# A change to a kernel

A Trainium2 kernel in Tile. Each change is traced through the code before it is run; then its result is given, and at the end why.

## The inputs

From the reference program:

~~~python
D_MODEL = 1024
BATCH = 1
SEQ = 1024
DEPTH = 1
N_MEM = 256
D_MIX = D_MODEL
ML_HEADS = 4
ML_DH = D_MIX // 2 // ML_HEADS
ML_W = ML_HEADS * ML_DH
ML_CHUNK = 64
CONV_W = 4
FX_HEADS = 8
FX_DH = (D_MIX - ML_W) // FX_HEADS
FX_W = FX_HEADS * FX_DH
Q_BLOCK = 128
X_HEADS = 4
X_DH = D_MODEL // X_HEADS
D_FF = 4 * D_MODEL
EPS = 1e-6
IN_SIZES = (2 * ML_W, ML_W, ML_W, ML_HEADS, ML_HEADS, FX_W, FX_W, FX_W, FX_HEADS)
IN_COLS = 4 * ML_W + 2 * ML_HEADS + 3 * FX_W + FX_HEADS
kernel_name = "hymba_mlstm_fox_hybrid"
_drawn_inputs = setup_inputs
def setup_inputs(seed: int = 0) -> dict:
    key = jax.random.key(seed)
    ks = jax.random.split(key, 24)
    f32 = jnp.float32
    def w(k, shape, fan_in):
        return jax.random.normal(k, shape, f32) * (fan_in ** -0.5)
    def gain(k, shape):
        return 1.0 + 0.1 * jax.random.normal(k, shape, f32)
    def small(k, shape):
        return 0.01 * jax.random.normal(k, shape, f32)
    return {
        "x": jax.random.normal(ks[0], (BATCH, SEQ, D_MODEL), f32),
        "mem": jax.random.normal(ks[1], (BATCH, N_MEM, D_MODEL), f32),
        "ln1": gain(ks[2], (DEPTH, D_MODEL)),
        "w_in": w(ks[3], (DEPTH, D_MODEL, IN_COLS), D_MODEL),
        "ml_conv_w": w(ks[4], (DEPTH, CONV_W, 2 * ML_W), CONV_W),
        "ml_conv_b": small(ks[5], (DEPTH, 2 * ML_W)),
        "ml_b_i": small(ks[6], (DEPTH, ML_HEADS)),
        "ml_b_f": 3.0 + 0.1 * jax.random.normal(ks[7], (DEPTH, ML_HEADS), f32),
        "ml_norm": gain(ks[8], (DEPTH, ML_W)),
        "fx_b_f": 3.0 + 0.1 * jax.random.normal(ks[9], (DEPTH, FX_HEADS), f32),
        "w_out": w(ks[10], (DEPTH, D_MIX, D_MODEL), D_MIX),
        "ln_x": gain(ks[11], (DEPTH, D_MODEL)),
        "ln_mem": gain(ks[12], (DEPTH, D_MODEL)),
        "w_xq": w(ks[13], (DEPTH, D_MODEL, D_MODEL), D_MODEL),
        "w_xkv": w(ks[14], (DEPTH, D_MODEL, 2 * D_MODEL), D_MODEL),
        "w_xo": w(ks[15], (DEPTH, D_MODEL, D_MODEL), D_MODEL),
        "ln2": gain(ks[16], (DEPTH, D_MODEL)),
        "w_ff1": w(ks[17], (DEPTH, D_MODEL, D_FF), D_MODEL),
        "w_ff2": w(ks[18], (DEPTH, D_FF, D_MODEL), D_FF),
        "ln_f": gain(ks[19], (D_MODEL,)),
    }
def setup_inputs(seed=0):
    import zlib
    import numpy as np
    out = dict(_drawn_inputs(seed))
    spreads = {}
    factors = {'ml_conv_b': 8.0,
     'ml_b_i': 64.0,
     'ml_b_f': 30.192,
     'fx_b_f': 31.696,
     'ln_x': 5.23,
     'ln_mem': 3.704}
    for name, (base, spread) in spreads.items():
        noise = np.random.default_rng([zlib.crc32(name.encode()), seed]).standard_normal(out[name].shape)
        drawn = base * np.exp(spread * noise) if base else spread * noise
        out[name] = __import__('jax').numpy.asarray(drawn.astype(out[name].dtype))
    for name, factor in factors.items():
        out[name] = (out[name] * factor).astype(out[name].dtype)
    return out
~~~

## The kernel

This version passes the check below. Parts that the changes do not touch are left out, as marked.

~~~python
from contextlib import ExitStack, contextmanager
import numpy as np
import concourse.bass as bass
import concourse.tile as tile
from concourse import mybir
from concourse._compat import with_exitstack
F32 = mybir.dt.float32
F32R = mybir.dt.float32r
AF = mybir.ActivationFunctionType
ALU = mybir.AluOpType
PSUM = bass.MemoryType.PSUM
DRAM = bass.MemoryType.DRAM
COMPUTE = (mybir.EngineType.PE, mybir.EngineType.Activation, mybir.EngineType.DVE, mybir.EngineType.Pool)
P = 128
T = 1024
TH = 512
D = 1024
KT = D // P
# ... lines 19 to 22 left out
XH = 4
# ... lines 24 to 35 left out
def hybrid_layer(ctx: ExitStack, tc: tile.TileContext, a: dict, out: bass.AP):
    nc = tc.nc
    v, s, g = nc.vector, nc.scalar, nc.gpsimd
    pool = ctx.enter_context(tc.tile_pool(name="sb", bufs=1))
    psum = ctx.enter_context(tc.tile_pool(name="ps", bufs=1, space=PSUM))
    dram = ctx.enter_context(tc.tile_pool(name="dr", bufs=1, space=DRAM))
    count = [0]
    def name(tag):
        count[0] += 1
        return f"{tag}_{count[0]}"
    def sb(tag, shape, bufs, dt=F32):
        return pool.tile(shape, dt, tag=tag, name=name(tag), bufs=bufs)
    def act(dt=F32R):
        return sb("act", [P, 8, TH], 7, dt)
# ... lines 50 to 53 left out
    def w4(shape=(P, 1024), dt=F32):
        t = sb("w4", [P, 1024], 5, dt)[: shape[0]]
        return t.rearrange("p (a b) -> p a b", b=shape[2]) if len(shape) == 3 else t
    def z4():
        return sb("z4", [P, T + 3], 2)
    def w2(tag, n=512, dt=F32, p=P):
        return sb("r_" + tag, [P, 512], BUFS[tag], dt)[:p, :n]
    def col(tag, n=1, bufs=3):
        return sb("c_" + tag, [P, 8], bufs)[:, :n]
# ... lines 63 to 79 left out
    load = nc.sync.dma_start
# ... lines 81 to 120 left out
    def rotate(*tags):
        spare[tags] = spare.get(tags, -1) + 1
        return w2(tags[spare[tags] % len(tags)])
# ... lines 124 to 126 left out
    def weight_load(src, n=1024):
        raw = sb("wr", [P, 1024], 2)[:, :n]
        last_raw[:] = [load(raw, src)]
        return raw
    def weight_parts(raw):
        n = raw.shape[1]
        hi = sb("wh", [P, 1024], 3, F32R)[:, :n]
        lo = sb("wl", [P, 1024], 3, F32R)[:, :n]
# ... lines 135 to 168 left out
    def square_sum(acc, x, first, by=s, add=v, tag="c"):
        sq = acc if first else w2(tag)[:, : x.shape[-1]]
# ... lines 171 to 184 left out
    def to_row(dst, cols, n, at, bank=None):
# ... lines 186 to 193 left out
    def proj(w, x, tiles, kn=KT, order=None, into=None):
# ... lines 195 to 201 left out
    at = 0
# ... lines 203 to 205 left out
    kxd = dram.tile([XH, P, 2, 2, NM], F32, name="kxd")
    vxd = dram.tile([XH, P, 2, 2, NM], F32, name="vxd")
# ... lines 208 to 210 left out
    def mem_prepare():
        acc = w2("b")
        for i in range(KT // 2):
            if i == 2:
                yield
            raw = w2("f")
            load(raw.rearrange("p (k c) -> p k c", k=2), a["mem"][:, 2 * i : 2 * i + 2])
            square_sum(acc, raw, i == 0)
            hi = w2("p", dt=F32R)
# ... lines 220 to 244 left out
    raws = [sb("wr", [P, 1024], 2) for _ in range(2)]
    wg_raw = z4()[:, : KT * 16].rearrange("p (k c) -> p k c", k=KT)
    for k in range(KT):
        if k % 2 == 0:
            c = slice(k % 4 * 256, k % 4 * 256 + 512)
            load(raws[k // 4][:, c], a["w_mv"][0, k // 4, :, c])
# ... lines 251 to 258 left out
    ws = [(sb("wh", [P, 1024], 3, F32R), sb("wl", [P, 1024], 3, F32R)) for _ in range(2)] + [(w4(dt=F32R), z4()[:, :1024].bitcast(F32R))]
    ws = [both(w, lambda z: z[:, : n * WV].rearrange("p (k c) -> p k c", k=n)) for w, n in zip(ws, (3, 3, 2))]
    tiles = [[ps_tile(t)[:, :WV] for t in ts] for ts in (("mm", "tp", "m2", "tp"), ("sc", "sc", "sc"))]
    def cut_x(hf, k, n=1):
# ... lines 263 to 269 left out
    def cut_w(k):
        w = both(ws[k // 3], lambda z: z[:, k % 3, :256])
        split(*w, raws[k // 4][:, k % 4 * 256 : k % 4 * 256 + 256])
# ... lines 273 to 275 left out
    wide = [w4() for _ in range(3)]
# ... lines 277 to 281 left out
    small = w4()
# ... lines 283 to 346 left out
    on = w4((GW, T))
# ... lines 348 to 355 left out
        for hf in range(2):
# ... lines 357 to 360 left out
        for hf in range(2):
# ... lines 362 to 365 left out
        for hf in range(2):
# ... lines 367 to 377 left out
    def gate_cols():
# ... lines 379 to 383 left out
        cut = (w4(dt=F32R)[:GW], w4(dt=F32R)[:GW])
# ... lines 385 to 400 left out
    def conv_silu(n, hi, lo):
        w = weights(a["w_in"][n])
        z = z4()
        g.memset(z[:, 0:3], 0.0)
        for _, hf, ps in proj(w, h, 1):
            v.tensor_tensor(out=z[:, 3 + hf * TH : 3 + hf * TH + TH], in0=ps, in1=row[:, hf * TH : hf * TH + TH], op=ALU.mult)
        y = z4()[:, :T]
# ... lines 408 to 416 left out
    def carried(hd, y):
# ... lines 418 to 420 left out
        kw = w2("b")
# ... lines 422 to 426 left out
        kh, kl = w2("d", dt=F32R), w2("e", dt=F32R)
# ... lines 428 to 432 left out
        c32 = w2("c", P)
        s.activation(c32, ps[:, P : 2 * P], AF.Copy)
        v.tensor_tensor(out=c32, in0=ps[:, 0:P], in1=c32, op=ALU.add)
        c2 = w2("p", 2 * P, F32R)
# ... lines 437 to 441 left out
    def carry(hd, q, y, m1, c, n_):
        e = w2("c")
# ... lines 444 to 447 left out
        num, den = w2("f"), w2("b")
# ... lines 449 to 453 left out
    def ml_head(hd, q, k, og, num1, den1):
# ... lines 455 to 458 left out
        for hf in range(2):
            nmb = w2("a")
            load(nmb, rows[hd : hd + 1, hf * TH : hf * TH + TH].broadcast_to([P, TH]))
            num = ov_()
            acc = den1 if hf else w2("b")
            last = 4 * hf + 3
            for j in range(4 * hf, last + 1):
# ... lines 466 to 470 left out
                wt = acc if j == 0 else w2("c")
# ... lines 472 to 475 left out
                wh, wl = w2("d", dt=F32R), w2("e", dt=F32R)
# ... lines 477 to 481 left out
            sq = w2("c")
# ... lines 483 to 486 left out
            else:
                nsb = w2("f")
# ... lines 489 to 504 left out
        for hf in range(2):
            fb = w2("a")
# ... lines 507 to 515 left out
            yh, yl = w2("y", dt=F32R), y.bitcast(F32R)
# ... lines 517 to 520 left out
    def fx_project(which, n):
        w = weights(a["w_in"][12 + 4 * which + n])
        for _, hf, ps in proj(w, h, 1):
            lo = w2("p")
            v.scalar_tensor_tensor(out=lo, in0=ps, scalar=1.0 if which else FXD ** -0.5, in1=row[:, hf * TH : hf * TH + TH], op0=ALU.mult, op1=ALU.mult)
            hi = w2("p", dt=F32R)
# ... lines 527 to 535 left out
    def ml_project(hd):
        qk = quarters(F32R) if hd % 2 else [w4(dt=F32R) for _ in range(4)]
# ... lines 538 to 547 left out
        og = w4()
        for _, hf, ps in proj(weights(a["w_in"][8 + hd]), h, 1):
# ... lines 550 to 560 left out
    for hd in range(MLH):
# ... lines 562 to 566 left out
    for _ in range(2):
# ... lines 568 to 582 left out
    def fx_step():
        if coming:
            dst, src = coming.pop(0)
            load(dst.bitcast(F32), src)
    masks = []
    def mask():
        while masks:
            nc.tensor.matmul(masks.pop(0), identb, causal, start=False, stop=True)
# ... lines 591 to 626 left out
    class Values:
# ... lines 628 to 636 left out
        def cut(self):
            c = slice(self.d0 * P, TH)
            cut_turn[0] += 1
            if cut_turn[0] % 3:
                self.p = w2("d", dt=F32R), w2("e", dt=F32R)
            else:
                t = w4(dt=F32R)
# ... lines 644 to 654 left out
    def fx_close(hd, hf, ov):
        if hd % 2 == 0:
            om[hf] = w2("f")
        rng = slice(hd % 2 * FXD, hd % 2 * FXD + FXD)
        t = w2("c")
        s.activation(t[0:FXD], ov[FXD:], AF.Copy)
        v.tensor_tensor(out=om[hf][rng], in0=ov[0:FXD], in1=t[0:FXD], op=ALU.add)
    def fx_store(hd, hf):
        hi, lo = w2("y", dt=F32R), om[hf].bitcast(F32R)
# ... lines 664 to 667 left out
    def score_parts():
        for hd in range(FXH):
            for hf in range(2):
# ... lines 671 to 673 left out
                else:
                    t = [w4((P, 2, TH)) for _ in range(2)]
# ... lines 676 to 682 left out
    def fv_load(hd):
        t = w4((P, 8, P), F32R)
# ... lines 685 to 688 left out
        for hd in range(FXH):
# ... lines 690 to 697 left out
    x1d = dram.tile([2, P, KT, TH], F32, name="x1d")
    def mix_load(k0, k1, hf):
        t = act().rearrange("p (e k) c -> p e k c", e=2)
        for p_ in range(2):
            load(t[:, p_, : k1 - k0].bitcast(F32), mix[hf, p_, :, k0:k1])
        return [(t[:, 0, k], t[:, 1, k]) for k in range(k1 - k0)]
    def mix_tile(k, hf):
        t = z4()[:, :T].bitcast(F32R).rearrange("p (e c) -> p e c", e=2)
        for p_ in range(2):
# ... lines 707 to 750 left out
    def out_unit(hf, n):
# ... lines 752 to 761 left out
        def sink(x, ps):
            v.tensor_tensor(out=x, in0=ps, in1=x, op=ALU.add)
            load(x1d[hf, :, n], x)
        return [a["w_out_a"][n]], run
    units = []
    for n in range(XH):
        units += [key_unit(2 * n), value_unit(n), key_unit(2 * n + 1)]
    units += [out_unit(hf, n) for hf in range(2) for n in range(KT)]
    sources = [(u, src) for u, (srcs, _) in enumerate(units) for src in srcs]
    raws_, cuts_, halves = [], {}, [0]
    def raw_load():
        n = len(raws_)
        if n < len(sources):
            src = sources[n][1]
            raw = sb("wr", [P, 1024], 2)[:, : src.shape[-1]]
            last_raw[:] = [load(raw, src)]
            raws_.append(raw)
    def cut_half():
# ... lines 780 to 782 left out
        if e == 0:
            cuts_.setdefault(sources[n][0], []).append(tuple(sb(t, [P, 1024], 3, F32R)[:, :c] for t in ("wh", "wl")))
# ... lines 785 to 796 left out
    def filler():
        for u, (srcs, run) in enumerate(units):
            now[0] = u
            cut_for(u)
            yield from run(cuts_.pop(u))
# ... lines 802 to 806 left out
    def slot(values, until):
        with in_order():
# ... lines 809 to 811 left out
            while ended:
                fx_close(*ended[0])
                hd, hf, _ = ended.pop(0)
# ... lines 815 to 820 left out
            while adds and not closing and len(adds) >= (LAG if x else 1):
                y = adds.pop(0)
# ... lines 823 to 837 left out
            while exped:
                exped.pop(0).scale()
# ... lines 840 to 848 left out
            elif stores:
                fx_store(*stores.pop(0)[:2])
# ... lines 851 to 859 left out
            if until and n < len(sources) and (e or sum(u >= now[0] for u, _ in sources[:n]) < 3):
# ... lines 861 to 885 left out
    for step in fill:
        n, e = divmod(halves[0], 2)
        if n < len(sources) and (e or sum(u >= now[0] for u, _ in sources[:n]) < 3):
# ... lines 889 to 895 left out
    for hf in range(2):
        hi, lo = act(), act()
        acc = w2("b")
        def full_sink(n, hf, ps):
            t = rotate("p", "d", "e")
            with tc.issue_after(last_raw[0].ins):
                got = load(t, x1d[hf, :, n])
# ... lines 903 to 905 left out
            v.tensor_tensor(out=t, in0=ps, in1=t, op=ALU.add)
            done = load(x1d[hf, :, n], t)
            split(hi[:, n], lo[:, n], t, vec[:, VEC["ln_x"] + n :][:, 0:1])
            square_sum(acc, t, n == 0)
            if hf == 1 and n == KT - 3:
                mix_done.append(done)
            if hf and n == 2:
                rsqrt_sums(acc0, rcol[:, 0:4], 4)
            if hf and n == 4:
                row_second(0)
        def row_second(hf):
            at = slice(hf * TH, hf * TH + TH)
            to_row(row[:, at], rcol[:, 4 * hf : 4 * hf + 4], 4, rowd[2:3, at])
        out_proj(a["w_out_b"], mix_fx[hf], hf, full_sink)
        h2.append((hi, lo))
        acc0 = acc
    def cross_head(hd, hf):
        q = []
        for kk in range(2):
            t = [rotate(*tags).bitcast(F32R) for tags in ((("b",), ("c",)), (("p",), ("a", "y")))[kk]]
            for _, _, ps in proj(weights(a["w_xq"][2 * hd + kk]), h2, 1, order=[(hf, 0)], into=ps_tile(("mm", "m2")[kk])):
                split(*t, ps, 1.0 / 16.0)
            q.append(t)
        kx, vx = w4(dt=F32R), w4(dt=F32R)
        with tc.issue_after(mix_done[0].ins):
            load(kx.bitcast(F32), kxd[hd].rearrange("p e k c -> p (e k c)"))
            load(vx.bitcast(F32), vxd[hd].rearrange("p e m c -> p (e m c)"))
        kx, vx = (t.rearrange("p (e k c) -> p e k c", e=2, k=2) for t in (kx, vx))
        vx_parts = (vx[:, 0], vx[:, 1])
        pts = [(w2("d", dt=F32R), w2("e", dt=F32R)) for _ in range(2)]
        pr = (w4() if hf and hd == XH - 1 else z4()[:, :T]).rearrange("p (i c) -> p i c", i=4)
        den, rden, mxc = col("den", 4), col("rden", 4), col("mx", 4)
        sps = [sc().rearrange("p (i c) -> p i c", i=2) for _ in range(2)]
        for i in range(4):
            sp = sps[i // 2]
            for kk in range(2):
                mm3(sp[:, i % 2], both(q[kk], lambda z: z[:, i * P : (i + 1) * P]), (kx[:, 0, kk], kx[:, 1, kk]), kk == 0, kk == 1)
            if i % 2:
                v.tensor_reduce(out=mxc[:, i - 1 : i + 1], in_=sp, axis=mybir.AxisListType.X, op=ALU.max, negate=True)
                v.tensor_tensor(out=mxc[:, i - 1 : i + 1], in0=mxc[:, i - 1 : i + 1], in1=rcol[:, 4 * hf + i - 1 : 4 * hf + i + 1], op=ALU.mult)
        for i in range(4):
            s.activation(pr[:, i], sps[i // 2][:, i % 2], AF.Exp, bias=mxc[:, i : i + 1], scale=rcol[:, 4 * hf + i : 4 * hf + i + 1], accum_out=den[:, i : i + 1])
        v.reciprocal(rden, den)
        for i in range(4):
            g.tensor_scalar(out=pr[:, i], in0=pr[:, i], scalar1=rden[:, i : i + 1], scalar2=1.0, op0=ALU.mult, op1=ALU.mult)
        yield
        for m in range(2):
            ps = tp()
            for i in range(4):
                nc.tensor.transpose(ps[:, i * P : (i + 1) * P], pr[:, i, m * P : (m + 1) * P], ident)
            split(*pts[m], ps)
        for kk in range(2):
            n = 2 * hd + kk
            ov = ov_()
            for m in range(2):
                mm3(ov, both(vx_parts, lambda z: z[:, m, kk * P : (kk + 1) * P]), pts[m], m == 0, m == 1)
            o_sink(n, hf, ov)
    x2d = dram.tile([P, KT // 2, 2, 2, TH], F32, name="x2d")
    ys, free = [{}, {}], []
    def y_next(n, hf):
        if not free:
            i = len(ys[0]) + len(ys[1])
            if i < 10:
                x = w4()
                free.extend((x[:, :TH], x[:, TH:]))
            else:
                free.append(w2("def"[(i - 10) % 3]))
        ys[hf][n] = free.pop(0)
    NB = 8
    ORDER = ("11", "t1", "t3", "t2", "21", "t4", "22")
    right = [dram.tile([7, P, 2, 2, TH], F32, name=f"right{b}") for b in range(NB - 1)]
    plain = dram.tile([4, P, 2, 2, TH], F32, name="plain")
    cycle = ("sc", "mm", "tp", "sc", "m2", "tp", "sc", "ov")
    def bank():
        turn[0] += 1
        return ps_tile(cycle[turn[0] % 8])
    def sub(out_, x, y, by=v):
        by.tensor_tensor(out=out_, in0=x, in1=y, op=ALU.subtract)
    def h_tile():
        t = act()
# ... lines 986 to 993 stand in the diff
    todo = {2 * b + k: (b, k, 4 * b + k, 4 * b + 2 + k) for b in range(NB) for k in range(2)}
    todo.update({p_ - XP: (0, 0, 2 * p_, 2 * p_ + 1) for p_ in range(XP)})
    cuts = {}
    def left_up(p_, group):
        if group == 0:
            raws[p_] = raw_pair(p_, *todo[p_][2:])
        r1, r2 = raws[p_]
        x11, x12, x21, x22 = r1[:, :TH], r1[:, TH:], r2[:, :TH], r2[:, TH:]
        hi, lo = (sb(t, [P, 1024], 3, F32R) for t in ("wh", "wl"))
        if group < 2:
            split(hi, lo, (r1, r2)[group])
        else:
# ... lines 1006 to 1012 stand in the diff
            s3 = thirds[p_] = w2("e") if p_ > 1 else x11
            sub(s3, x11, x21, by)
            by.tensor_tensor(out=x21, in0=x21, in1=x22, op=ALU.add)
            sub(x22, x22, s3, by)
            sub(x12, x12, x22, by)
        for e in range(2):
            cuts[p_, ((1, 2), (5, 6), (3, 7))[group][e]] = both((hi, lo), lambda t: t[:, e * TH : e * TH + TH].rearrange("p (k c) -> p k c", k=4))
        if group == 2:
            del raws[p_]
    raws, thirds = {}, {}
    RIGHTS = {1: "11", 2: "21", 5: "t1", 6: "t2", 3: "22", 7: "t3", 4: "t4"}
    NP = 2 * NB
    both_of = lambda p_, order=RIGHTS: [(q_, i) for i in order for q_ in (p_, p_ + 1)]
    xo_jobs = [(p_, i) for p_ in (-4, -3) for i in (1, 2, 5)] + both_of(-XP, (6, 3, 7, 4)) + both_of(2 - XP, (1, 2, 5, 6, 7, 4, 3))
    jobs = xo_jobs + both_of(0)
    for p_ in range(2, NP - 1):
        jobs += [(p_, i) for i in (1, 5, 6, 2)] + ([(p_ - 1, 4)] if p_ > 2 else []) + [(p_, 3), (p_, 7)]
    jobs += [(NP - 1, 1), (NP - 1, 6), (NP - 2, 4)] + [(NP - 1, i) for i in (5, 7, 2, 3, 4)]
    GROUP = {1: 0, 2: 0, 5: 1, 6: 1, 7: 2, 3: 2}
    first = {}
    for at, (p_, i) in enumerate(jobs):
        if i in GROUP:
            first.setdefault((p_, GROUP[i]), at)
    prep = sorted(first, key=first.get)
    LEAD = 5
    def prepare(at):
        while prep and first[prep[0]] <= at + LEAD:
            left_up(*prep.pop(0))
    def cut_h(c, hf, ks=range(4)):
        k0 = 4 if c in ("21", "22", "t4") else 0
        for k in ks:
            ins = split(H[c][0][:, k], H[c][1][:, k], ys[hf][k0 + k])
        return ins
    O = {}
    od = {c: dram.tile([4, P, TH], F32, name="od_" + c) for c in ("11", "12", "21", "22", "t1", "t2")}
    def o_cut(c, k, x):
        if k == 0:
            O[c] = h_tile()
        split(O[c][0][:, k], O[c][1][:, k], x)
    def o_sink(n, hf, ov):
        k = n % 4
        o = w2("f")
        s.activation(o, ov, AF.Copy)
        load(od[f"{n // 4 + 1}{hf + 1}"][k], o)
# ... lines 1057 to 1071 stand in the diff
            load(t, od[of][k])
        return c, k, x, y
    def o_late_cut(c, k, x, y):
        sub(x, x, y, g)
        o_cut(c, k, x)
    accs = [w2("b") for _ in range(2)]
    inv = gcol.rearrange("p a b -> p (a b)")[:, :8]
    def norm_factors(hf):
        ps = bank()
        sum_cols(ps[:, 0:4], accs[hf], 4)
        c = slice(4 * hf, 4 * hf + 4)
        v.tensor_scalar(out=inv[:, c], in0=ps[:, 0:4], scalar1=1.0 / D, scalar2=EPS, op0=ALU.mult, op1=ALU.add)
        for _ in range(2):
            v.tensor_tensor(out=inv[:, c], in0=inv[:, c], in1=rcol[:, c], op=ALU.mult)
    summed = [0, 0]
    def x2_done(n, hf):
        t = ys[hf][n]
        load(x2d[:, n // 2, n % 2, hf], t)
        square_sum(accs[hf], t, summed[hf] == 0, add=g if summed[hf] % 2 else v, tag="p")
        summed[hf] += 1
        v.scalar_tensor_tensor(out=t, in0=t, scalar=vec[:, VEC["ln2"] + n : VEC["ln2"] + n + 1], in1=row[:, hf * TH : hf * TH + TH], op0=ALU.mult, op1=ALU.mult)
    xo_banks = ["mm", "m2", "sc", "sc", "sc", "tp", "mm", "m2", "tp", "ov", "sc", "sc"]
# ... lines 1094 to 1103 stand in the diff
            at_ = {1: "a", 2: "a", 5: "c", 3: "c", 6: "b", 7: "b", 4: "b"}[i]
            if i in (1, 5, 6):
                setattr(self, at_, ps_tile(xo_banks.pop(0)))
            ps = getattr(self, at_)
            for k in range(4):
                mm3(ps, both(l, lambda t: t[:, k]), both(r, lambda t: t[:, k]), i in (1, 5, 6) and k == 0, k == 3, True)
            if i == 1:
                p1 = w2("p")
                s.activation(p1, ps, AF.Copy)
                for n_, hf in ((n + 1, 1), (n, 1), (n + 1, 0)):
                    g.tensor_tensor(out=ys[hf][n_], in0=p1, in1=ys[hf][n_], op=ALU.add)
                return
            n_, hf = {2: (n, 0), 5: (n + 1, 1), 6: (n, 1), 3: (n, 1), 7: (n + 1, 1), 4: (n + 1, 0)}[i]
            y = ys[hf][n_]
            v.tensor_tensor(out=y, in0=ps, in1=y, op=ALU.add)
            if i not in (5, 6):
                x2_done(n_, hf)
    outs = {}
    def out_job(at):
        prepare(at)
        p_, i = jobs[at]
        if p_ not in outs:
            outs[p_] = OutPair(p_)
        outs[p_].run(i, cuts.pop((p_, i)))
    def second(k):
        sub(ys[0][k], ys[1][4 + k], ys[0][k], g)
        cut_h("t2", 0, (k,))
    def third(k):
        sub(ys[1][k], ys[1][4 + k], ys[1][k], g)
        cut_h("t3", 1, (k,))
# ... lines 1134 to 1142 stand in the diff
                for at in range(LAST):
                    out_job(at)
            for _ in steps:
                pass
            if hf == 0 and hd < 2:
                (row_second(1) if hd else rsqrt_sums(acc0, rcol[:, 4:8], 4))
    order_late = [(c, k) for c in ("t3", "t4") for k in range(4)]
    for at in range(LAST, NX):
        out_job(at)
        if 4 <= at < 12:
            o_late_cut(*o_late(*order_late[at - 4]))
        p_, i = jobs[at]
        if p_ == -1:
            if i == 1:
                H["11"] = h_tile()
                cut_h("11", 0)
            elif i == 2:
                H["t1"] = h_tile()
                for k in range(4):
                    sub(ys[0][k], ys[1][k], ys[0][k], g)
                    cut_h("t1", 0, (k,))
            elif i == 5:
                H["21"] = h_tile()
                cut_h("21", 0, (0, 2))
            elif i == 4:
                cut_h("21", 0, (1, 3))
    H.update({c: h_tile() for c in ("t2", "22", "t3", "t4")})
    rest = [lambda k=k: second(k) for k in range(4)] + [lambda k=k: cut_h("22", 1, (k,)) for k in range(4)] + [lambda k=k: third(k) for k in range(4)] + [lambda k=k: fourth(k) for k in range(4)]
    def squared(x, y):
        s.activation(x, y, AF.Relu)
        s.activation(x, x, AF.Square)
    unused = []
    class Pair:
        def __init__(self, p_):
            self.p_ = p_
            self.u, self.t = {}, {}
        def add(self, out_, ps, x):
            v.tensor_tensor(out=out_, in0=ps, in1=x, op=ALU.add)
        def run(self, i, l):
            r = H[RIGHTS[i]]
            at_ = {1: "a", 2: "a", 5: "c", 3: "c", 6: "b", 7: "b", 4: "b"}[i]
            if i in (1, 5, 6):
                setattr(self, at_, bank())
            ps = getattr(self, at_)
            for k in range(4):
                mm3(ps, both(l, lambda t: t[:, k]), both(r, lambda t: t[:, k]), i in (1, 5, 6) and k == 0, k == 3, True)
            u = self.u
            if i == 1:
                self.p1 = w2("p") if self.p_ > 1 else row[:, TH * (self.p_ % 2) :][:, :TH]
                s.activation(self.p1, ps, AF.Copy)
            elif i == 2:
                u["11"] = rotate("a", "y") if self.p_ > 1 else w2("p")
                squared(u["11"], ps)
            elif i == 5:
                if self.p_ == NP - 1:
                    u["22"] = unused.pop()
                else:
                    t = w4()
                    u["22"], self.t1 = t[:, :TH], t[:, TH:]
                    if self.p_ == NP - 2:
                        unused.append(self.t1)
                self.add(u["22"], ps, self.p1)
            elif i in (6, 3):
                if "12" not in u:
                    u["12"] = w2("f")
                    self.add(u["12"], ps, self.p1)
                else:
                    self.add(u["12"], ps, u["12"])
                    squared(u["12"], u["12"])
            elif i == 7:
                self.add(u["22"], ps, u["22"])
                squared(u["22"], u["22"])
            elif i == 4:
                u["21"] = self.p1
                self.add(u["21"], ps, u["21"])
                squared(u["21"], u["21"])
    def put(dst, x):
        hi = w2("d", dt=F32R)
        split(hi, x.bitcast(F32R), x)
        load(dst[0], hi.bitcast(F32))
        load(dst[1], x)
    def put_right(b, k, pair, last):
        u, t1, t = pair.u, pair.t1, pair.t
        u11, u12, u22 = (u[c] for c in ("11", "12", "22"))
        to = lambda c: [right[b][ORDER.index(c), :, p_, k] for p_ in range(2)]
        def one():
            sub(t1, u12, u11)
            load(to("11")[1], u11)
        def two():
            x = w4()
            t[2], t[4] = x[:, :TH], x[:, TH:]
            sub(t[2], u22, t1)
            sub(u12, u22, u12, g)
            load(to("t1")[1], t1)
        def four():
            sub(t[4], t[2], u["21"])
# ... lines 1239 to 1245 left out
    after = [None]
    def left(src):
        q = sb("wr", [P, 1024], 2)
        after[0] = load(q, src)
        q = q.rearrange("p (q c) -> p q c", q=4)
        q21, q11, q12, q22 = (q[:, i] for i in range(4))
        sums = z4()[:, :1024].rearrange("p (q c) -> p q c", q=4)
# ... lines 1253 to 1255 left out
        hq, lq = (w4(dt=F32R)[:, :768].rearrange("p (q c) -> p q c", q=3) for _ in range(2))
        split(hq, lq, q[:, 1:])
        hs, ls = (sb(t, [P, 1024], 3, F32R).rearrange("p (q c) -> p q c", q=4) for t in ("wh", "wl"))
# ... lines 1259 to 1262 left out
    held = []
    def stretch(n):
        x = x2d[:, n // 2, n % 2].rearrange("p h c -> p (h c)")
        if not held:
            held.append(w4())
            load(held[0], x)
        else:
            t = held.pop()
# ... lines 1271 to 1275 left out
    for at, (p_, i) in enumerate(jobs[NX:]):
        prepare(NX + at)
        for _ in range(2):
            if rest and at:
                rest.pop(0)()
        if at in (3, 6):
# ... lines 1282 to 1284 left out
        if at > 31 and at % 8 in (0, 7) and stretches:
            stretch(stretches[0])
            if at % 8 == 7:
                stretches.pop(0)
        if at == len(jobs) - NX - 3:
            lefts = left(a["w_ff2q"][0, 0])
        for _ in range(2 if len(later) > 5 else 1):
            if later:
                later.pop(0)()
        pair = pairs.setdefault(p_, Pair(p_))
        pair.run(i, cuts.pop((p_, i)))
# ... lines 1296 to 1316 left out
    def split_whole():
        while whole:
            hi, lo = whole.pop(0)
# ... lines 1320 to 1336 left out
        for i, hf in ((0, 1), (1, 0)):
            g.tensor_tensor(out=x[:, i, hf], in0=x[:, i, hf], in1=x[:, 1, 1], op=op)
    for at, (b, m) in enumerate(steps):
# ... lines 1340 to 1355 left out
        held = {}
        for i, of, y, op in ((1, 1, x22, ALU.add), (5, 5, x22, ALU.add), (7, 7, x22, ALU.add), (6, 6, x22, ALU.add), (2, 1, x11, ALU.add), (4, 5, x21, ALU.subtract), (3, 7, x12, ALU.subtract)):
# ... lines 1358 to 1373 left out
    def last_weights(i):
# ... lines 1375 to 1377 left out
        else:
            w[i] = w4(dt=F32R), w4(dt=F32R)
# ... lines 1380 to 1410 left out
    def part(at, hf, c0, c1):
# ... lines 1412 to 1414 left out
        acc = w2("b")
# ... lines 1416 to 1432 left out
    with in_order():
        part(1, 1, 0, 256)
        part(2, 1, 256, TH)
        for _ in ending:
# ... lines 1437 to 1485 left out
~~~

## The check

Each version is built for the chip and then run in the instruction-level simulator with its race detector on. The run must end, and the outputs must be finite and agree with the reference within bounds. A version can fail by a data race, a semaphore race, a deadlock, NaN or inf, wrong values, a read of memory that it has not written, or a refusal by the build. The simulator fills memory that was never written with NaN and refuses most reads of bytes that still belong to an earlier tile. Tile gives a tile its slot at its first write; tiles of one tag take their slots in the order in which the code first writes them, while other ready work may be reordered; a deadlock over slots is found when the kernel is built.

## Change 1, to the kernel above

~~~diff
--- before.py
+++ after.py
@@ -986,8 +986,9 @@
         return t[:, 0:4], t[:, 4:8]
     H = {}
     XP = XH
+    halves_of = lambda x: (x[:, :TH], x[:, TH:])
     def raw_pair(p_, n0, n1):
-        raws = [z4()[:, :1024] if p_ % 2 == 0 and p_ >= 0 or p_ % 2 and p_ < 0 else sb("wr", [P, 1024], 2) for _ in range(2)]
+        raws = [sb("wr", [P, 1024], 2) if p_ % 2 else z4()[:, :1024] for _ in range(2)]
         for raw, n in zip(raws, (n0, n1)):
             load(raw, a["w_ff1" if p_ >= 0 else "w_xo"][n])
         return raws
@@ -1006,7 +1007,7 @@
             for c, x in ((slice(0, TH), x12), (slice(TH, 2 * TH), thirds.pop(p_))):
                 split(hi[:, c], lo[:, c], x)
         if group == 0:
-            h22, l22 = (w2(t, dt=F32R) for t in ("bc" if p_ > 1 else "cc" if p_ % 2 else "ay"))
+            h22, l22 = halves_of(w4(dt=F32R)) if p_ == -XP else (w2(t, dt=F32R) for t in ("bc" if p_ > 1 else "cc" if p_ % 2 else "ay"))
             split(h22, l22, x22)
             cuts[p_, 4] = both((h22, l22), lambda t: t.rearrange("p (k c) -> p k c", k=4))
             by = g
@@ -1057,15 +1058,18 @@
         if hf == 0:
             o_cut("21" if n > 3 else "11", k, o)
             return
-        w = w4()
-        old, new = w[:, :TH], w[:, TH:]
-        load(old, od["t1" if n > 3 else "11"][k])
+        if k % 2 == 0:
+            olds[:] = halves_of(w4())
+            for e in range(2):
+                load(olds[e], od["t1" if n > 3 else "11"][k + e])
+        new = olds[k % 2]
         c = "t2" if n > 3 else "t1"
         if n > 3:
             o_cut("22", k, o)
-        sub(new, o, old)
+        sub(new, o, new)
         load(od[c][k], new)
         o_cut(c, k, new)
+    olds = []
     def o_late(c, k):
         x, y = w2("d"), w2("e")
         for t, of in ((x, {"t3": "22", "t4": "21"}[c]), (y, {"t3": "12", "t4": "t2"}[c])):
@@ -1094,10 +1098,9 @@
     class OutPair:
         def __init__(self, p_):
             self.n = todo[p_][2]
-            for n in (self.n, self.n + 1):
-                for hf in range(2):
-                    y_next(n, hf)
-                    load(ys[hf][n], x1d[hf, :, n])
+            for k, hf in ((0, 0), (1, 1), (0, 1), (1, 0)):
+                y_next(self.n + k, hf)
+                load(ys[hf][self.n + k], x1d[hf, :, self.n + k])
         def run(self, i, l):
             n = self.n
             r = O[RIGHTS[i]]
@@ -1134,9 +1137,11 @@
     def fourth(k):
         sub(ys[0][4 + k], ys[0][4 + k], ys[0][k], g)
         cut_h("t4", 0, (k,))
-    NX, LAST = len(xo_jobs), 4
+    NX, LAST = len(xo_jobs), 3
     for hf in range(2):
         for hd in range(XH):
+            if hf and hd == XH - 1:
+                left_up(*prep.pop(0))
             steps = cross_head(hd, hf)
             next(steps)
             if hf and hd == XH - 1:
~~~

### Trace

1. Hunks in order.
   - `raw_pair`: odd `p_` takes tag `wr` (2 slots) and even takes `z4` (2 slots). For negative `p_` the two are swapped. `halves_of` is new.
   - `left_up`, group 0: for `p_ == -4`, `h22, l22` become the halves of one `w4` tile (5 slots) instead of tags `a` and `y`.
   - `o_sink`, `hf == 1`: one `w4` per two `n`, kept in `olds`, with the subtraction in place.
   - `OutPair.__init__`: the order of `y_next` becomes (0,0), (1,1), (0,1), (1,0).
   - `LAST` goes from 4 to 3, and one `left_up` runs before the last `cross_head`.

2. Names and indices. `XP = XH = 4` stands above `raw_pair`. `halves_of` is defined before any call, and so is `olds = []`, which `o_sink` reads only when called. `raws, thirds` and `prep` exist before the head loop. The `xo_jobs` are (-4,1), (-4,2), (-4,5), (-3,1), (-3,2), (-3,5); then indices 6 to 13 alternate -4 and -3 over 6, 3, 7, 4; then come 14 jobs for -2 and -1. So `NX` = 28. The head of `prep` is (-4,0), with `first` = 0, so the early `left_up(*prep.pop(0))` is group 0 of pair -4. `prepare(0)` then pops everything with `first` <= 5: (-4,1) at 2, (-3,0) at 3, (-3,1) at 5. Nothing is prepared twice or missed.

3. `z4` slots. The early call loads two `z4` tiles while earlier `pr` tiles may hold slots. `pr` of `hd` 1 and 2 is released by their transposes, which stand earlier in the code. Does head 3 then need `z4`, with both held by `raws[-4]`? The line `w4() if hf and hd == XH - 1` gives it a `w4`. `raws[-4]` ends at group 2, whose first job is (-4,3), index 8, prepared at 3. The next `z4` pair is for -2, first job 14, prepared at 9. No overlap is forced.

4. `wr` slots. The weights of `w_xq[6]` and `w_xq[7]` pass through `wr` in head 3. Pair -3 takes both slots in `prepare(0)`, after those weights are written in code order, and their cuts free them. Had -4 stayed in `wr`, head 3's weights would have queued behind it. Pair -3 ends at its group 2 (first job 9, prepared at 4), and pair -1 comes later.

5. `wh`/`wl`, 3 slots each. Pair -4 group 0 holds one until jobs 0 and 1. The two `w_xq` weights take the others and leave after `proj`; the body of `weights` is left out, so one pair of parts per call is taken from `weight_parts`. Then (-4,1) and (-3,0) take two, and (-3,1) must wait for group 0. Could that wait close a cycle? Jobs 0 and 1 need `O["11"]`, `O["21"]`, bank `mm` and the `ys` loads, none of which needs the cut of (-3,1). Waiting writes do not stop other ready work, so no cycle.

6. `w4` slots around the last head, in order of first write: h22(-4), kx, vx, pr, ys1, ys2, olds(6), ys3, ys4, ys5.
   - h22, kx, vx, pr and ys1 make five. Earlier holders are head 2's kx, vx and olds, which end without head 3.
   - ys2 (job 0, `OutPair(-4)`) needs a slot: kx ends with the score matmuls, before the `yield`. Held: h22, vx, pr, ys1, ys2.
   - Jobs 1 and 2 are (-4,2) and (-4,5), the same pair. With `LAST = 3`, `OutPair(-3)` is not built inside this window.
   - olds(6) needs a slot: pr ends with the transposes into `tp()`, which need no `olds`.
   - ys3 at job 3 takes vx, done after the `ov` of n = 7. ys4 takes olds, done after the store and cut for n = 7.

   Held then: h22 and ys1 to ys4, five of five.

7. Does h22 get out before ys5? The parts `cuts[-4, 4]` are used by job 12, (-4,4). ys5 is first asked for at job 14, by `OutPair(-2)`, where `i` = 8. Job 12 needs `O["t4"]`, filled by `o_late` at `at` 8 to 11 through tags `d` and `e`, not `w4`. Jobs 3 to 12 need only ys1 to ys4. So the slot comes free in time, with no wait that returns to itself.

8. `o_sink` by hand, `hf == 1`. n = 0: k = 0, `olds` loaded from `od["11"][0]` and `[1]`, both written in `hf == 0`. n = 1: k = 1, `new = olds[1]`, already loaded. n = 4: `od["t1"][0]` and `[1]`, stored at n = 0 and 1 of this half. n = 6: `[2]` and `[3]`, stored at n = 2 and 3. So the read of `k + e` ahead of its turn never meets an unwritten row. `sub(new, o, new)` computes o - old, as before. Output and `in1` coincide element for element, and the Trainium skill's vector-engine page warns of partial overlap for single-source 2-port modes, which a two-tensor op lacks. The store and `o_cut` then read the difference; Tile orders both after the write.

9. h22 as operand. `halves_of` gives two [P, 512] float32r slices, the same shape as the former `w2` tiles; `k c` = 4 x 128 splits 512. The two halves are disjoint columns. The `g` subtractions later change x22 in place, after `split(h22, l22, x22)` reads it. x11, used as `s3`, lies in a `z4` raw that stays until group 2.

10. `OutPair` order. Each `ys` key is set once per pair: (n,0), (n+1,1), (n,1), (n+1,0), and each load goes to its own key, so values do not move. `i` counts 0 to 15, tiles at 0, 2, 4, 6, 8, then `def` by turn. What changes is which key shares a tile. `w4` tile 1 is now ys0[0] and ys1[1]; its last use is `fourth(0)`, as before. Tile 5 is ys0[4] and ys1[5], also `fourth(0)`. Tiles 2 to 4 end at `fourth(1)` to `fourth(3)`.

11. Tags `d`, `e`, `f`. `f` now holds ys0[6] and ys0[7], freed by `fourth(2)` and `fourth(3)`; before, ys1[7] left at `third(3)`. `Pair` wants `f` at (0,6), trip 6, while `fourth(2)` is popped at trip 8. Can this lock? `fourth` is a `g` subtraction and a split into `H["t4"]`; the `act` slots it needs come from `O`, finished with the `xo_jobs`. It reads no `Pair` result, so a waiting `u["12"]` cannot hold it back. `BUFS` is left out, but the counts per tag are unchanged. `e` with ys0[5] is freed by `fourth(1)` at trip 7, and `thirds[2]` is prepared only at trip 9.

12. PSUM. `xo_banks` is popped in the same job order. Only (-3,1) with its `sc` moves after the last head's tail, which leaves `mm` and `m2` in use beside `tp` and `ov`. Start flags are unchanged: `i in (1, 5, 6) and k == 0`.

13. Weighing. No fault was met. The tightest place is `w4` with h22 held from before the last head until job 12; the printed order has exactly five holders and never needs a sixth before a release. The riskiest new access is `load(olds[e], od[...][k + e])`, closed by `load(od[c][k], new)` and the `hf == 0` stores for earlier n. The remaining doubt lies in the omitted `BUFS` and `weights`. The forecast is that the version should pass.

Verdict before the run: it passes the check (chance of passing: 86 in 100).

### Result

The version passed the check.

## Why change 1 passed

A near version deadlocked:

~~~text
DeadlockException: Deadlock detected!
Tile wr_1667_8857 (needed by I-8859, InstDMACopy from kernel.py::993) is waiting for a slot of tag 'wr' of pool 'sb' (bufs=2); all of that tag's slots are held by wr_1613_8543, wr_1666_8856.
Tile w4_1636_8671 (needed by I-8672, InstDMACopy from kernel.py::1064) is waiting for a slot of tag 'w4' of pool 'sb' (bufs=5); all of that tag's slots are held by w4_1586_8411, w4_1621_8563, w4_1622_8566, w4_1628_8623, w4_1629_8626.
Tile wh_1639_8696 (needed by I-8698, InstActivation from kernel.py::97) is waiting for a slot of tag 'wh' of pool 'sb' (bufs=3); all of that tag's slots are held by wh_1611_8539, wh_1619_8559, wh_1626_8617.
[cut]
~~~

From that version to this one:

~~~diff
--- before.py
+++ after.py
@@ -1138,5 +1138,5 @@
         sub(ys[0][4 + k], ys[0][4 + k], ys[0][k], g)
         cut_h("t4", 0, (k,))
-    NX, LAST = len(xo_jobs), 4
+    NX, LAST = len(xo_jobs), 3
     for hf in range(2):
         for hd in range(XH):
~~~

The place most likely to break is tag `w4`, five slots, across the last `cross_head`. `NX, LAST = len(xo_jobs), 3` keeps it right: `for at in range(LAST)` then runs only (-4,1), (-4,2) and (-4,5), so only two `ys` tiles of `OutPair(-4)` are first written before the `olds[:] = halves_of(w4())` of n = 6. That tile can follow `pr`, which needs no `olds`.

With `LAST` 4, job 3, (-3,1), builds `OutPair(-3)` in the same window, so two more `w4` tiles come ahead of `olds` in code order. The message shows the result: `w4_1636_8671`, needed by a DMA copy, waits while five tiles hold the tag. By their numbering they are likely the `halves_of(w4())` tile of pair -4 (w4_1586_8411) and the four `ys` tiles.

None can leave. The pair -4 tile goes only at (-4,4), which needs `O["t4"]`; `o_late` builds that from `od["t2"]`, and the missing `olds` is needed to write that. The `ys` tiles serve later work still. The `wh` and `wr` waits are likely consequences: parts of (-4,1) last until job (-4,6), which needs `O["t2"]`.

The rule, that tiles of one tag are first written in code order, comes from the check's text; the build reports the cycle, so no program reached a chip.

The trace in hindsight. The forecast was right. Step 6 decided it, with step 7: it listed the first writes of `w4`, and "With `LAST = 3`, `OutPair(-3)` is not built inside this window" is exactly the difference from the near version. The counts hold on recount: 28 jobs, (-4,4) at index 12, `ys` request 8 at job 14, `fourth(2)` on trip 8. Steps 5 and 11 rested on the left-out `weights` and `BUFS`; the pass settles that no slot cycle arises from them in this build. Step 12's bank order drew no objection in the simulator, which settles nothing about the chip.

To carry over. When work is interleaved into another routine's tail, list the first writes of each shared tag in code order, and check that the tail's own tile can get a slot from a holder whose release does not depend on that tile.
